# Two-layer conditioned network with gated FFNs, state-space mixer and attention

A Trainium2 kernel in Tile, and a series of changes to it. Each change is traced through the code, then its result is given.

Each of two layers runs a gated feed-forward block, a mixer made of a state-space scan and latent attention, and a second feed-forward block. Weights arrive by DMA into `raw` tiles, and `split` turns most of them into a high and a low part on ScalarE and on VectorE or GpSimdE, so that `mm3` forms a near-fp32 product from three matmuls into one PSUM bank. In `ffn` the `while` loop keeps at most 13 `mid` tiles live: it fills 13, consumes a chunk of `FCH`, and fills again. Steps of `ada_steps` are woven in through `tick`, and the state-space output work is passed into the attention phase. Tile pools with a fixed slot count per tag hold the on-chip buffers, and semaphores generated from the recorded accesses order the engines.

## The inputs

The reference program's inputs, by name, type and shape:

~~~text
x_prompt: float32 [1, 512, 1024]
x_sample: float32 [8, 4, 1024]
c_prompt: float32 [1, 1024]
c_sample: float32 [8, 1024]
cache_ckv: float32 [2, 160, 128, 256]
cache_kr: float32 [2, 160, 128, 64]
state_ssm_re: float32 [2, 8, 64, 64]
state_ssm_im: float32 [2, 8, 64, 64]
page_table: int32 [8, 16]
ada_w: float32 [2, 1024, 9216]
ada_b: float32 [2, 9216]
norm_ffn1: float32 [2, 1024]
ffn1_up: float32 [2, 1024, 5632]
ffn1_down: float32 [2, 2816, 1024]
norm_mix: float32 [2, 1024]
w_in: float32 [2, 1024, 3776]
q_norm: float32 [2, 384]
w_uq: float32 [2, 384, 1536]
kv_norm: float32 [2, 256]
w_uk: float32 [2, 256, 8, 128]
w_uv: float32 [2, 256, 8, 128]
ssm_a_re: float32 [2, 64, 64]
ssm_a_im: float32 [2, 64, 64]
ssm_log_dt: float32 [2, 64]
ssm_b_re: float32 [2, 64, 64, 16]
ssm_b_im: float32 [2, 64, 64, 16]
ssm_c_re: float32 [2, 64, 16, 64]
ssm_c_im: float32 [2, 64, 16, 64]
ssm_d: float32 [2, 1024]
w_glu: float32 [2, 1024, 2048]
w_out: float32 [2, 1024, 1024]
norm_ffn2: float32 [2, 1024]
ffn2_up: float32 [2, 1024, 5632]
ffn2_down: float32 [2, 2816, 1024]
final_norm: float32 [1024]
~~~

## The kernel

This version passes the check below. Parts that the changes do not touch are left out, as marked.

~~~python
from contextlib import ExitStack
import concourse.bass as bass
import concourse.tile as tile
from concourse import mybir
from concourse.masks import make_identity
F32 = mybir.dt.float32
F32R = mybir.dt.float32r
I32 = mybir.dt.int32
AF = mybir.ActivationFunctionType
ALU = mybir.AluOpType
PSUM = bass.MemoryType.PSUM
DRAM = bass.MemoryType.DRAM
P = 128
D = 1024
KD = 8
NPR = 512
NSM = 32
NT = NPR + NSM
HN = NT // 2
HP = (HN, NPR - HN)
DFF = 2816
NFF = 22
FCH = ((0, 6), (6, 14), (14, 22))
NMID = 13
EPS = 1e-6
DEPTH = 2
class Net:
    def __init__(self, ctx, tc, t):
        self.ctx, self.tc, self.nc, self.t = ctx, tc, tc.nc, t
        pool = lambda name, bufs, **k: ctx.enter_context(tc.tile_pool(name=name, bufs=bufs, **k))
        self.cst = pool("cst", 1)
        self.rawp = pool("rawp", 4)
        self.whl = pool("whl", 12)
        self.hp = pool("hp", 8)
        self.fillers = []
        self.xn = 0
        self.share = True
        self.tmp = pool("tmp", 2)
        self.ps = pool("ps", 8, space=PSUM)
        self.nsplit = 0
        self.ps_n = 0
    def psum(self, tag="ps", dt=F32):
        return self.ps.tile([P, 512], dt, tag=tag, name=tag)
    def raw(self, src, n):
        r = self.rawp.tile([P, 1024], F32, tag="raw", name="raw")
        self.nc.sync.dma_start(out=r[:, :n], in_=src)
        return r
    def split(self, r, n):
        nc = self.nc
        hi = self.whl.tile([P, 1024], F32R, tag="whl", name="whi")
        lo = self.whl.tile([P, 1024], F32R, tag="whl", name="wlo")
        nc.scalar.copy(hi[:, :n], r[:, :n])
        e = nc.gpsimd if self.nsplit % 2 and self.share else nc.vector
        self.nsplit += 1
        e.tensor_sub(lo[:, :n], r[:, :n], hi[:, :n].bitcast(F32))
        return hi, lo
    def unit(self, src, n):
        return self.split(self.raw(src, n), n)
    def mm3(self, out, w, c0, m, rhs, first, last):
        nc = self.nc
        wh, wl = w
        rh, rl = rhs
        s = slice(c0, c0 + m)
        nc.tensor.matmul(out, wh[:, s], rh, start=first, stop=False)
        nc.tensor.matmul(out, wh[:, s], rl, start=False, stop=False)
        nc.tensor.matmul(out, wl[:, s], rh, start=False, stop=last)
    def setup(self):
        nc, t, cst = self.nc, self.t, self.cst
        self.ident = cst.tile([P, P], F32, tag="ident", name="ident")
        make_identity(nc, self.ident)
        self.ones = cst.tile([P, P], F32, tag="ones", name="ones")
        nc.vector.memset(self.ones, 1.0)
        self.cs = cst.tile([P, KD, 32], F32, tag="cs", name="cs")
        c = self.tmp.tile([P, KD, 32], F32, tag="th", name="c")
        th = self.tmp.tile([P, KD, 32], F32, tag="th", name="cth")
        nc.sync.dma_start(out=c, in_=t["cT"])
        nc.scalar.activation(th, c, AF.Tanh, scale=0.5)
        nc.vector.scalar_tensor_tensor(th, th, 1.0, c, ALU.add, ALU.mult)
        nc.vector.tensor_scalar(self.cs, th, 0.5, None, ALU.mult)
        self.adab = cst.tile([P, DEPTH, 9, KD], F32, tag="adab", name="adab")
        nc.sync.dma_start(out=self.adab, in_=t["ada_b"])
        self.ng = cst.tile([P, DEPTH, 3, KD], F32, tag="ng", name="ng")
        nc.sync.dma_start(out=self.ng, in_=t["norms"])
        self.mod = {}
    def open_x(self, src):
        self.xpool = self.tc.alloc_tile_pool(name=f"x{self.xn}", bufs=1, side="right", reuse_waits="tile")
        self.xn += 1
        self.x = self.xpool.tile([P, KD, NT], F32, tag="x", name="x")
        for k in range(KD):
            self.nc.sync.dma_start(out=self.x[:, k], in_=src[:, k])
    def close_x(self):
        self.xpool.release()
    def tick(self, n=1):
        for _ in range(n):
            while self.fillers:
                try:
                    next(self.fillers[0])
                    break
                except StopIteration:
                    self.fillers.pop(0)
    def flush(self):
        while self.fillers:
            self.tick()
    def ada(self, l, i):
        for _ in self.ada_steps(l, i):
            pass
    def ada_steps(self, l, i):
# ... lines 108 to 116 left out
        e = self.tmp.tile([P, 256], F32, tag="th", name="adae")
# ... lines 118 to 121 left out
        m = self.cst.tile([P, KD, 9], F32, tag=f"mod{i}", name=f"mod{i}", bufs=2)
# ... lines 123 to 135 left out
    def rstd(self, ps, n, inv):
        nc, tmp = self.nc, self.tmp
        v = tmp.tile([P, HN], F32, tag="nv", name="nv", bufs=1)
        y = tmp.tile([P, HN], F32, tag="ny", name="ny")
        a = tmp.tile([P, HN], F32, tag="na", name="na", bufs=1)
# ... lines 141 to 148 left out
    def sumsq_start(self, hf):
        self.ssq = getattr(self, "ssq", {})
        self.ssq[hf] = []
    def norm_sq(self, hf, k):
        nc = self.nc
        c = slice(hf * HN, hf * HN + HN)
        q = self.tmp.tile([P, HN], F32, tag="sq", name="sq")
        nc.scalar.activation(q, self.x[:, k, c], AF.Square)
        if k == 0:
            self.acc = getattr(self, "acc", {})
            self.acc[hf] = self.tmp.tile([P, HN], F32, tag=f"acc{hf}", name=f"acc{hf}", bufs=1)
            nc.gpsimd.tensor_copy(self.acc[hf], q)
        elif k < KD - 1:
            nc.gpsimd.tensor_add(self.acc[hf], self.acc[hf], q)
        else:
            ps = self.psum()
            nc.tensor.matmul(ps[:, :HN], self.ones, self.acc[hf], start=True, stop=False)
            nc.tensor.matmul(ps[:, :HN], self.ones, q, start=False, stop=True)
            return self.rstd(ps[:, :HN], HN, 1.0 / D)
    def norm_h(self, hf, y, l, j):
# ... lines 169 to 173 left out
        for q in range(2):
            hi = self.hp.tile([P, 4, HN], F32R, tag="h", name="hhi")
            lo = self.hp.tile([P, 4, HN], F32R, tag="h", name="hlo")
            t = self.tmp.tile([P, 4, HN], F32, tag="ht", name="ht", bufs=1)
# ... lines 178 to 191 left out
    def norm(self, l, j):
        for hf in range(2):
            for k in range(KD):
                y = self.norm_sq(hf, k)
            self.h[hf] = self.norm_h(hf, y, l, j)
    def hop(self, hf, k):
        hi, lo = self.h[hf][k // 4]
        return hi[:, k % 4], lo[:, k % 4]
    def resid(self, m, hf, ps, g):
        nc = self.nc
        c0, np_ = hf * HN, HP[hf]
        xx = self.x[:, m, c0:c0 + np_]
        nc.vector.scalar_tensor_tensor(xx, ps[:, :np_], g[:, m, 0:1], xx, ALU.mult, ALU.add)
        if np_ < HN:
            s = self.tmp.tile([P, 8, 4], F32, tag="rs", name="rs")
            nc.vector.tensor_mul(s, ps[:, np_:HN].rearrange("p (b t) -> p b t", t=4),
                                 g[:, m, 1:9].unsqueeze(2).to_broadcast([P, 8, 4]))
            xs = self.x[:, m, c0 + np_:c0 + HN]
            nc.vector.tensor_add(xs, xs, s.rearrange("p b t -> p (b t)"))
    def ffn(self, l, j, up, down, pool, spill=None):
        g = self.mod[l, 3 * j + 2] if (l, 3 * j + 2) in self.mod else None
        nc = self.nc
        mid = {}
        def do_up(ms):
            for m in ms:
                wa = self.unit(up[m], D)
                wb = self.unit(up[NFF + m], D)
                mt = pool.tile([P, 2, 2, HN], F32R, tag="mid", name="mid")
                mid[m] = mt
                for hf in range(2):
                    pa, pb = self.psum(), self.psum()
                    for w, ps in ((wa, pa), (wb, pb)):
                        for k in range(KD):
                            self.mm3(ps[:, :HN], w, k * P, P, self.hop(hf, k), k == 0, k == KD - 1)
                    th = self.tmp.tile([P, HN], F32, tag="th", name="th")
                    nc.scalar.activation(th, pa[:, :HN], AF.Tanh, scale=0.5)
                    nc.vector.scalar_tensor_tensor(th, th, 1.0, pa[:, :HN], ALU.add, ALU.mult)
                    nc.vector.tensor_mul(th, th, pb[:, :HN])
                    nc.scalar.copy(mt[:, hf, 0], th)
                    nc.vector.tensor_sub(mt[:, hf, 1], th, mt[:, hf, 0].bitcast(F32))
                self.tick(2)
        def do_down(c, last):
            m0, m1 = FCH[c]
            n = m1 - m0
            g = self.mod[l, 3 * j + 2]
            def one(w, m, hf):
                ps = self.psum()
                for k in range(n):
                    mt = mid[m0 + k]
                    self.mm3(ps[:, :HN], w, k * P, P, (mt[:, hf, 0], mt[:, hf, 1]), k == 0, k == n - 1)
                self.resid(m, hf, ps, g)
                if last:
                    self.norm_tail(hf, m, spill)
            ws = {}
            late = 4 if last else KD
            for m in range(KD):
                ws[m] = self.unit(down[m][:, m0 * P:m1 * P], n * P)
                one(ws[m], m, 0)
                if m < late:
                    one(ws[m], m, 1)
                self.tick(1)
            if last:
                last(0)
                for m in range(late, KD):
                    one(ws[m], m, 1)
                last(1)
        done, live, c = 0, 0, 0
        while done < NFF:
            n = min(NMID - live, NFF - done)
            do_up(range(done, done + n))
            done, live = done + n, live + n
            if c < len(FCH) - 1 and done >= FCH[c][1] and (live == NMID or done == NFF):
                do_down(c, None)
                live -= FCH[c][1] - FCH[c][0]
                c += 1
        self.flush()
        do_down(c, self.after)
    def norm_tail(self, hf, m, spill):
        y = self.norm_sq(hf, m)
        if m == KD - 1:
            self.y[hf] = y
        if spill is not None:
            c = slice(hf * HN, hf * HN + HN)
            self.nc.sync.dma_start(out=spill[:, m, c], in_=self.x[:, m, c])
    def s5_setup(self, pool):
        nc, t = self.nc, self.t
        V = nc.vector
        N = 64
        def new(name, w=N, dt=F32):
            return pool.tile([P, w], dt, tag=f"s5{name}", name=f"s5{name}", bufs=1)
# ... lines 282 to 285 left out
        MAGIC = 12582912.0
        def rnd(out, x, s):
            V.tensor_scalar(out, x, s, MAGIC, ALU.mult, ALU.add)
            V.tensor_scalar(out, out, MAGIC, None, ALU.subtract)
        def poly(out, x, cs):
            V.tensor_scalar(out, x, cs[0], cs[1], ALU.mult, ALU.add)
            for c in cs[2:]:
                V.tensor_mul(out, out, x)
                V.tensor_scalar(out, out, c, None, ALU.add)
        def expo(x, w, nm):
            n, r, o = new(nm + "n", w), new(nm + "r", w), new(nm + "o", w)
# ... lines 297 to 332 left out
        pw = pool.tile([P, 9, 2, N], F32, tag="s5pw", name="s5pw", bufs=1)
# ... lines 334 to 337 left out
        tp = pool.tile([P, 8, N], F32, tag="s5tp", name="s5tp", bufs=1)
        def cmul(out, a, b, k):
            br = b[:, 0].unsqueeze(1).to_broadcast([P, k, N])
            bi = b[:, 1].unsqueeze(1).to_broadcast([P, k, N])
            x = tp[:, :k]
            V.tensor_mul(out[:, :k, 0], a[:, :k, 0], br)
            V.tensor_mul(x, a[:, :k, 1], bi)
            V.tensor_sub(out[:, :k, 0], out[:, :k, 0], x)
            V.tensor_mul(out[:, :k, 1], a[:, :k, 0], bi)
            V.tensor_mul(x, a[:, :k, 1], br)
            V.tensor_add(out[:, :k, 1], out[:, :k, 1], x)
# ... lines 349 to 351 left out
        l1, den, f = new("l1"), new("den"), pool.tile([P, 2, N], F32, tag="s5f", name="s5f", bufs=1)
# ... lines 353 to 365 left out
        fp = pool.tile([P, 8, 2, N], F32, tag="s5fp", name="s5fp", bufs=1)
# ... lines 367 to 370 left out
        sq = pool.tile([P, 2, DEPTH, 64, 10], F32, tag="s5sq", name="s5sq", bufs=1)
        ng = pool.tile([P, 9, N], F32, tag="s5ng", name="s5ng", bufs=1)
        V.tensor_scalar(ng, pw[:, :, 1], -1.0, None, ALU.mult)
        nr = pool.tile([P, 9, N], F32, tag="s5nr", name="s5nr", bufs=1)
# ... lines 375 to 377 left out
        def two(a, b):
            x = pool.tile([P, 2, N], F32, tag="s5two", name="s5two", bufs=3)
            nc.scalar.copy(x[:, 0], a)
            nc.scalar.copy(x[:, 1], b)
            pt = self.psum()
            nc.tensor.transpose(pt[:, :P], x.rearrange("p a q -> p (a q)"), self.ident)
            return pt
# ... lines 385 to 392 left out
        self.lam = self.cst.tile([P, DEPTH, 2, 4, 32], F32, tag="lam", name="lam")
# ... lines 394 to 400 left out
        zt = pool.tile([P, 16, 112], F32, tag="s5z", name="s5z", bufs=1)
# ... lines 402 to 405 left out
    def s5_states(self, l, pool, vh, b):
        nc, t = self.nc, self.t
        F = pool.tile([P, 2, 4, 128], F32, tag="s5F", name="s5F", bufs=1)
        Bt = pool.tile([P, 2, 4, 192], F32, tag="s5B", name="s5B", bufs=1)
        U = pool.tile([P, 2, 4, 72], F32, tag="s5U", name="s5U", bufs=1)
# ... lines 411 to 417 left out
        W = pool.tile([P, 2, 4, 128], F32, tag="s5W", name="s5W", bufs=1)
        t1 = pool.tile([P, 8, 128], F32, tag="s5t", name="s5t", bufs=1)
        Ff, Bf, Wf = (a.rearrange("p h g q -> p (h g) q") for a in (F, Bt, W))
        nc.vector.tensor_mul(t1, Ff, Bf[:, :, 0:128])
        nc.vector.tensor_sub(Wf[:, :, 0:64], t1[:, :, 0:64], t1[:, :, 64:128])
        t2 = pool.tile([P, 8, 128], F32, tag="s5t", name="s5t2", bufs=1)
        nc.vector.tensor_mul(t2, Ff, Bf[:, :, 64:192])
        nc.vector.tensor_add(Wf[:, :, 64:128], t2[:, :, 0:64], t2[:, :, 64:128])
        for q in range(2):
            ps = self.psum()
            pv = ps[:, :288].rearrange("p (i r k) -> p i r k", i=2, r=2)
            for i in range(2):
                for ri in range(2):
                    for gh in range(2):
                        nc.tensor.matmul(pv[64 * gh:64 * gh + 64, i, ri], W[:, gh, 2 * q + i, 64 * ri:64 * ri + 64],
                                         U[:, gh, 2 * q + i], start=True, stop=True)
            nc.scalar.copy(vh[:, :, 4 * b + 2 * q:4 * b + 2 * q + 2, :].rearrange("p r g k -> p g r k"), pv)
    def s5_scan(self, l, pool, vh):
        nc, t = self.nc, self.t
        E = nc.gpsimd
        lam = self.lam[:, l, 0]
        for k in range(1, 64):
            a = pool.tile([P, 2, 32], F32, tag="s5a", name="s5a")
            b = pool.tile([P, 2, 32], F32, tag="s5b", name="s5b")
            E.tensor_mul(a, lam[:, 0:2], vh[:, :, :, k - 1])
            E.tensor_mul(b, lam[:, 2:4], vh[:, ::-1, :, k - 1])
            E.tensor_add(a, a, vh[:, :, :, k])
            E.tensor_add(vh[:, :, :, k], a, b)
        nc.scalar.dma_start(out=self.o["ssm_p"][l], in_=vh[:, :, :, 63])
        h0t = self.tmp.tile([P, 2, 2, 32, 8], F32, tag="ht", name="s5h0", bufs=1)
        h0, tt = h0t[:, 0], h0t[:, 1]
        nc.sync.dma_start(out=h0, in_=t["h0_scan"][l])
        l4 = self.lam[:, l, 1]
        hs = vh[:, :, :, 64:72]
        for r in range(2):
            E.tensor_mul(tt[:, r], l4[:, r].unsqueeze(2).to_broadcast([P, 32, 8]), h0[:, r])
            E.tensor_add(hs[:, r], hs[:, r], tt[:, r])
            E.tensor_mul(tt[:, r], l4[:, 2 + r].unsqueeze(2).to_broadcast([P, 32, 8]), h0[:, 1 - r])
            E.tensor_add(tt[:, r], hs[:, r], tt[:, r])
        nc.scalar.dma_start(out=self.o["ssm_s"][l], in_=tt)
    def s5_out(self, l, pool, vh, b):
        nc, t = self.nc, self.t
        E = nc.gpsimd
        gh, gi = b // 4, (b % 4) * 8
        S = pool.tile([P, 2, 8, 10], F32, tag="s5S", name="s5S")
        C = pool.tile([P, 8, 64], F32, tag="s5C", name="s5C", bufs=1)
        U = self.hp.tile([P, 8, 72], F32, tag="h", name="s5Uo")
        H = pool.tile([P, 8, 72], F32, tag="s5H", name="s5H", bufs=1)
# ... lines 466 to 470 left out
        for ri in range(2):
            nc.scalar.copy(H[64 * ri:64 * ri + 64, :, 9:72], vh[64 * gh:64 * gh + 64, ri, gi:gi + 8, 0:63])
        W2 = self.hp.tile([P, 8, 9, 16], F32, tag="h", name="s5W2")
        t1 = self.hp.tile([P, 8, 9, 16], F32, tag="h", name="s5t1")
# ... lines 475 to 477 left out
        E.tensor_mul(W2, s0, C[:, :, 0:16].unsqueeze(2).to_broadcast(bc))
        E.tensor_mul(t1, s1, C[:, :, 16:32].unsqueeze(2).to_broadcast(bc))
        E.tensor_add(W2, W2, t1)
        Bs = pool.tile([P, 8, 32], F32, tag="s5Bs", name="s5Bs", bufs=1)
        t2 = pool.tile([P, 8, 16], F32, tag="s5t3", name="s5t3", bufs=1)
        E.memset(Bs[:, :, 16:32], 0.0)
        E.tensor_mul(Bs[:, :, 0:16], S[:, 0, :, 9:10].to_broadcast([P, 8, 16]), C[:, :, 32:48])
        E.tensor_mul(t2, S[:, 1, :, 9:10].to_broadcast([P, 8, 16]), C[:, :, 48:64])
        E.tensor_add(Bs[:, :, 0:16], Bs[:, :, 0:16], t2)
        pk = self.psum()
        kv = pk[:, :256].rearrange("p (q w) -> p q w", q=2)
# ... lines 489 to 493 left out
        K = pool.tile([P, 2, 128], F32, tag="s5K", name="s5K", bufs=1)
# ... lines 495 to 501 left out
        W3 = self.hp.tile([P, 8, 128], F32, tag="h", name="s5W3")
# ... lines 503 to 506 left out
        Y = pool.tile([P, 8, 72], F32, tag="s5Y", name="s5Y", bufs=1)
# ... lines 508 to 518 left out
    def s5_act(self, l, pool):
        nc = self.nc
        z = [[(self.hp.tile([P, 4, HN], F32R, tag="h", name="zhi"), self.hp.tile([P, 4, HN], F32R, tag="h", name="zlo"))
              for q in range(2)] for hf in range(2)]
        for b in range(8):
            y = pool.tile([P, 8, 72], F32, tag="s5y", name="s5y")
            w = pool.tile([P, 8, 72], F32, tag="s5w", name="s5w")
# ... lines 526 to 531 left out
            for hf in range(2):
                hi, lo = z[hf][b // 4]
                for dst, src in (((0, 256), w[:, 4 * hf:4 * hf + 4, 8:72]), ((256, 272), w[:, 2 * hf:2 * hf + 2, 0:8])):
                    h = hi[:, b % 4, dst[0]:dst[1]].rearrange("p (t k) -> p t k", t=src.shape[1])
                    o = lo[:, b % 4, dst[0]:dst[1]].rearrange("p (t k) -> p t k", t=src.shape[1])
                    nc.scalar.copy(h, src)
                    nc.vector.tensor_sub(o, src, h.bitcast(F32))
        return z
    def rope(self, ps, hf, dst, pool):
        nc = self.nc
        c = slice(hf * HN, hf * HN + HN)
        t2 = self.tmp.tile([P, HN], F32, tag="sq", name="rt2")
        for a, b in ((0, 1), (1, 0), (2, 3), (3, 2)):
            nc.vector.tensor_mul(t2[32 * a:32 * a + 32], ps[32 * b:32 * b + 32, :HN], self.rsin[32 * a:32 * a + 32, c])
        t1 = self.tmp.tile([P, HN], F32, tag="th", name="rt1")
        nc.vector.tensor_mul(t1, ps[:, :HN], self.rcos[:, c])
        nc.vector.tensor_add(dst, t1, t2)
    def split2(self, hi, lo, src):
        self.nc.scalar.copy(hi, src)
        self.nc.vector.tensor_sub(lo, src, hi.bitcast(F32))
    def proj(self, w, m0):
        out = []
        for hf in range(2):
            ps = self.psum()
            for k in range(KD):
                self.mm3(ps[:, :HN], w, k * P, P, self.hop(hf, k), k == 0, k == KD - 1)
            out.append(ps)
        return out
    def small_norm(self, raw, nk, width):
        nc = self.nc
        ys = []
        for hf in range(2):
            c = slice(hf * HN, hf * HN + HN)
            ps = self.psum()
            for k in range(nk):
                q = self.tmp.tile([P, HN], F32, tag="sq", name="sqs")
                nc.scalar.activation(q, raw[:, k, c], AF.Square)
                nc.tensor.matmul(ps[:, :HN], self.ones, q, start=k == 0, stop=k == nk - 1)
            ys.append(self.rstd(ps[:, :HN], HN, 1.0 / width))
        return ys
    def mixer(self, l):
        nc, t, tc = self.nc, self.t, self.tc
        with ExitStack() as ctx:
            pool = lambda c, name, bufs: c.enter_context(tc.tile_pool(name=f"{name}{l}", bufs=bufs, reuse_waits="tile"))
            self.whl = pool(ctx, "whlm", 8)
            self.share = False
            sm = pool(ctx, "sm", 1)
            qn = sm.tile([P, 8, NSM], F32, tag="qn", name="qn")
            qr = sm.tile([P, 2, 8, 8, 4], F32, tag="qr", name="qr")
            nc.gpsimd.memset(qr[64:128, 0], 0.0)
            nc.gpsimd.memset(qr[0:64, 1], 0.0)
            cks = sm.tile([P, 2, NSM], F32, tag="cks", name="cks")
            krs = sm.tile([P, NSM], F32, tag="krs", name="krs")
            with ExitStack() as cat:
                vh = pool(cat, "vh", 1).tile([P, 2, 32, 72], F32, tag="vh", name="vh")
                ck = pool(cat, "ck", 1)
                ckh = ck.tile([P, 2, NPR], F32R, tag="ckh", name="ckh")
                ckl = ck.tile([P, 2, NPR], F32R, tag="ckl", name="ckl")
                krh = ck.tile([P, NPR], F32R, tag="krh", name="krh")
                krl = ck.tile([P, NPR], F32R, tag="krl", name="krl")
                cqh = ck.tile([P, 3, NT], F32R, tag="cqh", name="cqh")
                cql = ck.tile([P, 3, NT], F32R, tag="cql", name="cql")
                with ExitStack() as c:
                    self.w_in(l, pool(c, "p1", 2), ckh, ckl, krh, krl, cqh, cql, cks, krs, vh)
                with ExitStack() as c:
                    so = pool(c, "so", 1)
                    self.attn_prompt(l, pool(c, "at", 2), ckh, ckl, krh, krl, cqh, cql, qn, qr,
                                     lambda b: self.s5_out(l, so, vh, b))
            with ExitStack() as c:
                mxp = pool(c, "mx", 8)
                mix = [[mxp.tile([P, 4, HN], F32R, tag="mx", name="mx") for _ in range(2)] for _ in range(4)]
                ym = mxp.tile([P, 3, 8, NSM], F32, tag="ym", name="ym", bufs=1)
                with ExitStack() as c2:
                    gl = pool(c2, "gl", 2)
                    with ExitStack() as c3:
                        z = self.s5_act(l, pool(c3, "sa", 2))
                    with ExitStack() as c3:
# ... lines 609 to 612 left out
    def w_in(self, l, pool, ckh, ckl, krh, krl, cqh, cql, cks, krs, vh):
# ... lines 614 to 616 left out
        for m in range(8):
            ut = pool.tile([P, 8, 80], F32, tag="ut", name="ut")
            nc.gpsimd.memset(ut[:, 0:4, 0:8], 0.0)
            nc.gpsimd.memset(ut[:, 4:8, 72:80], 0.0)
            for hf, ps in enumerate(self.proj(self.unit(wi[6 + m], D), m)):
                np_ = HP[hf]
# ... lines 623 to 630 left out
            for r in range(8):
                nc.sync.dma_start(out=us[r, m], in_=ut[:, r])
            if m % 4 == 3 and m > 3:
                for b in range(8):
                    self.s5_states(l, pool, vh, b)
        self.s5_scan(l, pool, vh)
        raw = pool.tile([P, 3, NT], F32, tag="craw", name="kvraw", bufs=1)
        for m in range(2):
            for hf, ps in enumerate(self.proj(self.unit(wi[m], D), m)):
                nc.scalar.copy(raw[:, m, hf * HN:hf * HN + HN], ps[:, :HN])
        for hf, y in enumerate(self.small_norm(raw, 2, 256)):
            for m in range(2):
                x = raw[:, m, hf * HN:hf * HN + HN]
                nc.vector.scalar_tensor_tensor(x, x, g_kv[:, m:m + 1], y, ALU.mult, ALU.mult)
        self.split2(ckh, ckl, raw[:, 0:2, 0:NPR])
        nc.vector.tensor_copy(cks, raw[:, 0:2, NPR:])
        nc.sync.dma_start(out=self.o["ckv"][l], in_=raw[:, 0:2])
        kr = self.tmp.tile([P, NT], F32, tag="ht", name="kr", bufs=1)
        for hf, ps in enumerate(self.proj(self.unit(wi[2], D), 2)):
            self.rope(ps, hf, kr[:, hf * HN:hf * HN + HN], pool)
        self.split2(krh, krl, kr[:, 0:NPR])
        nc.vector.tensor_copy(krs, kr[:, NPR:])
        nc.sync.dma_start(out=self.o["kr"][l], in_=kr[0:64])
        cq = pool.tile([P, 3, NT], F32, tag="craw", name="cqraw", bufs=1)
        for m in range(3):
# ... lines 656 to 662 left out
        for m in range(16):
            for hf, ps in enumerate(self.proj(self.unit(wi[14 + m], D), m)):
                gt = self.tmp.tile([P, HN], F32, tag="th", name="gt")
                nc.scalar.activation(gt, ps[:, :HN], AF.Tanh, scale=0.5)
                nc.sync.dma_start(out=self.gscr[l, m, :, hf * HN:hf * HN + HN], in_=gt)
    def attn_prompt(self, l, pool, ckh, ckl, krh, krl, cqh, cql, qn, qr, between):
        nc, t = self.nc, self.t
        scale = 192.0 ** -0.5
        def q_tile(w, c0):
            out = []
            for hf in range(2):
                ps = self.psum()
                for k in range(3):
                    s = slice(hf * HN, hf * HN + HN)
                    self.mm3(ps[:, :HN], w, c0 + k * P, P, (cqh[:, k, s], cql[:, k, s]), k == 0, k == 2)
                out.append(ps)
            return out
        for h in range(8):
            if h % 4 == 0:
                wv = self.unit(t["w_uv"][l, h // 4], D)
                V = []
                for st in range(4):
# ... lines 685 to 692 left out
                    v = self.hp.tile([P, 2, 512], F32R, tag="h", name="v")
# ... lines 694 to 697 left out
            if h % 2 == 0:
                wn = self.unit(t["w_uqn"][l, h // 2], 768)
                rh = pool.tile([P, 2, NPR], F32R, tag="rh", name="rh", bufs=1)
                for hf, ps in enumerate(q_tile(wr, 384 * (h // 2 % 2))):
                    r = self.tmp.tile([P, HN], F32, tag="rr", name="rr", bufs=1)
# ... lines 703 to 705 left out
                    if np_ < HN:
                        for z in range(2):
                            for dup in range(2):
                                nc.vector.tensor_copy(qr[64 * dup:64 * dup + 64, dup, :, h + z],
                                                      r[64 * z:64 * z + 64, np_:].rearrange("p (b t) -> p b t", t=4))
            qt = pool.tile([P, 2, NPR], F32R, tag="qt", name="qt", bufs=1)
            for hf, ps in enumerate(q_tile(wn, 384 * (h % 2))):
# ... lines 713 to 717 left out
            kt = pool.tile([P, 2, NPR], F32R, tag="kt", name="kt", bufs=1)
# ... lines 719 to 724 left out
            for qb in range(4):
# ... lines 726 to 728 left out
                for i, (a, b) in enumerate(((0, 0), (0, 1), (1, 0))):
                    nc.tensor.matmul(s[:, :n], qt[:, a, qs], kt[:, b, :n], start=i == 0, stop=False)
                for a, b in ((0, krh), (0, krl), (1, krh)):
                    nc.tensor.matmul(s[:, :n], rh[rp, a, qs], b[rp, :n], start=False, stop=False)
                nc.tensor.matmul(s[:, qs], self.identr, self.maskr, start=False, stop=True)
                st = self.tmp.tile([P, 4], F32, tag="st", name="st", bufs=4)
                nc.vector.tensor_reduce(st[:, 0:1], s[:, :n], mybir.AxisListType.X, ALU.max)
                nc.vector.tensor_scalar(st[:, 1:2], st[:, 0:1], -scale, None, ALU.mult)
                p = pool.tile([P, n], F32, tag=f"p{qb}", name=f"p{qb}", bufs=1)
                nc.scalar.activation(p, s[:, :n], AF.Exp, bias=st[:, 1:2], scale=scale, accum_out=st[:, 2:3])
# ... lines 739 to 742 left out
            gt = pool.tile([P, NPR], F32, tag="ga", name="ga", bufs=1)
            nc.sync.dma_start(out=gt, in_=self.gscr[l, h, :, :NPR])
            for st in range(4):
# ... lines 746 to 749 left out
                x = pool.tile([P, 2, n], F32R, tag=f"pt{st}", name=f"pt{st}", bufs=1)
# ... lines 751 to 757 left out
    def attn_sample(self, l, pool, qn, qr, cks, krs, ym):
        nc, t = self.nc, self.t
        scale = 192.0 ** -0.5
        ql = pool.tile([P, 2, 8, 8, 4], F32, tag="ql", name="ql")
# ... lines 762 to 770 left out
        cn = pool.tile([NSM, 256], F32, tag="cn", name="cn")
# ... lines 772 to 775 left out
        ol = pool.tile([P, 2, 8, 8, 4], F32, tag="ol", name="ol")
        for bg in range(2):
            S = pool.tile([P, 2080], F32, tag="S", name="S")
            for pc4 in range(4):
                ps = self.psum()
                for c2 in range(2):
                    po = ps[:, 256 * c2:256 * c2 + 256]
                    for j in range(4):
                        b = 4 * bg + j
                        T = pool.tile([P, 2, 320], F32, tag="strm", name="T", bufs=8)
# ... lines 786 to 802 left out
            st = self.tmp.tile([P, 4], F32, tag="st", name="st", bufs=4)
# ... lines 804 to 807 left out
            PT = []
            for q in range(4):
                PT.append(pool.tile([P, 4, P], F32, tag="PT", name="PT", bufs=3))
# ... lines 811 to 817 left out
            pn = pool.tile([NSM, P], F32, tag="pn", name="pn")
            nc.vector.tensor_copy(pn, tp[:NSM, :P])
            o = self.psum()
            for c2 in range(8):
                for j in range(4):
                    b = 4 * bg + j
                    N = pool.tile([P, 2, 256], F32, tag="strm", name="N", bufs=8)
# ... lines 825 to 831 left out
            os_ = pool.tile([P, 256], F32, tag="os", name="os")
# ... lines 833 to 847 left out
    def page(self, out, src, b, j):
        nc = self.nc
        with ExitStack() as c:
            if len(self.paged) >= 12:
                c.enter_context(self.tc.issue_after(self.paged[-12]))
            r = nc.sync.value_load(self.pt[0:1, 16 * b + j:16 * b + j + 1], min_val=0, max_val=src.shape[0] - 1)
        i = nc.sync.dma_start(out=out, in_=src[bass.ds(r, 1)].rearrange("o p f -> (o p) f"))
        self.paged.append(i.ins if hasattr(i, "ins") else i)
    def page_rows(self, out, l, b, j):
        self.nc.gpsimd.indirect_dma_start(
            out=out, out_offset=None, in_=self.t["cache"].rearrange("l n p f -> (l n p) f"),
            in_offset=bass.IndirectOffsetOnAxis(ap=self.idx[l][:, 16 * b + j:16 * b + j + 1], axis=0))
    def glu(self, l, pool, z, mix, ym):
        nc, t = self.nc, self.t
        for m in range(8):
            wa = self.unit(t["w_glu"][l, m], D)
            wb = self.unit(t["w_glu"][l, 8 + m], D)
            ya = pool.tile([P, NPR], F32, tag="ya", name="ya")
            gb = pool.tile([P, NPR], F32, tag="gb", name="gb")
            nc.sync.dma_start(out=ya, in_=self.gscr[l, m, :, :NPR])
            nc.sync.dma_start(out=gb, in_=self.gscr[l, 8 + m, :, :NPR])
            for hf in range(2):
                pa, pb = self.psum(), self.psum()
# ... lines 871 to 874 left out
                th = self.tmp.tile([P, HN], F32, tag="th", name="gth")
                nc.scalar.activation(th, pb[:, :HN], AF.Tanh, scale=0.25)
                nc.vector.scalar_tensor_tensor(th, th, 1.0, pa[:, :HN], ALU.add, ALU.mult)
                dst = gb.rearrange("p (k r) -> p r k", r=8)[:, 4 * hf:4 * hf + 4]
                nc.vector.scalar_tensor_tensor(dst, dst, 1.0, th[:, 0:256].rearrange("p (r k) -> p r k", r=4), ALU.add, ALU.mult)
                nc.vector.tensor_copy(ym[:, 2, m].rearrange("p (b r) -> p r b", r=4)[:, 2 * hf:2 * hf + 2],
                                      th[:, 256:].rearrange("p (r b) -> p r b", r=2))
            nc.vector.scalar_tensor_tensor(gb, gb, 0.25, ya, ALU.mult, ALU.add)
            for hf in range(2):
                hi, lo = mix[2 * hf + m // 4]
                n = HP[hf]
                self.split2(hi[:, m % 4, :n], lo[:, m % 4, :n], gb[:, hf * HN:hf * HN + n])
        nc.vector.scalar_tensor_tensor(ym[:, 1], ym[:, 1], 1.0, ym[:, 2], ALU.add, ALU.mult)
        nc.vector.scalar_tensor_tensor(ym[:, 0], ym[:, 1], 0.25, ym[:, 0], ALU.mult, ALU.add)
        for q in range(2):
            hi, lo = mix[2 + q]
            self.split2(hi[:, :, HP[1]:], lo[:, :, HP[1]:], ym[:, 0, 4 * q:4 * q + 4])
    def w_out(self, l, mix):
        t = self.t
# ... lines 894 to 896 left out
        def one(m, hf):
            ps = self.psum()
            for k in range(KD):
                hi, lo = mix[2 * hf + k // 4]
                self.mm3(ps[:, :HN], ws[m], k * P, P, (hi[:, k % 4], lo[:, k % 4]), k == 0, k == KD - 1)
            self.resid(m, hf, ps, g)
            self.norm_tail(hf, m, None)
        for m in range(KD):
            ws[m] = self.unit(t["w_out"][l, m], D)
            one(m, 0)
            if m < late:
                one(m, 1)
        self.after(0)
        for m in range(late, KD):
            one(m, 1)
        self.after(1)
    def consts(self):
        nc, t, cst = self.nc, self.t, self.cst
        def load(name, shape, dt=F32):
            x = cst.tile(shape, dt, tag="c_" + name, name="c_" + name)
            nc.sync.dma_start(out=x, in_=t[name])
            return x
# ... lines 919 to 926 left out
        pf = self.tmp.tile([P, P], I32, tag="th", name="pf")
        io = self.tmp.tile([P, 1], I32, tag="st", name="io", bufs=4)
        idx = cst.tile([P, P], I32, tag="idx", name="idx")
# ... lines 930 to 934 left out
        for l in range(1, DEPTH):
            x = cst.tile([P, P], I32, tag=f"idx{l}", name=f"idx{l}")
            nc.vector.tensor_scalar(x, idx, float(l * t["cache"].shape[1] * P), None, ALU.add)
            self.idx.append(x)
        m = self.tmp.tile([P, P], F32, tag="th", name="cm")
        nc.sync.dma_start(out=m, in_=t["maskc"])
        self.identr = cst.tile([P, P], F32R, tag="identr", name="identr")
        self.maskr = cst.tile([P, P], F32R, tag="maskr", name="maskr")
        nc.scalar.copy(self.identr, self.ident)
        nc.scalar.copy(self.maskr, m)
    def scratch(self):
        dr = self.ctx.enter_context(self.tc.tile_pool(name="dr", bufs=1, space=DRAM))
        new = lambda name, shape: dr.tile(shape, F32, tag=name, name=name)
        self.fscr = [new(f"fscr{l}", [8, 64, 128]) for l in range(DEPTH)]
        self.sscr = new("sscr", [DEPTH, 2, P, 64, 10])
        self.kscr = [new(f"kscr{l}", [64, 16, 240]) for l in range(DEPTH)]
        self.uscr = [new(f"uscr{l}", [P, 64, 80]) for l in range(DEPTH)]
        self.yscr = [new(f"yscr{l}", [D, 8, 72]) for l in range(DEPTH)]
        self.gscr = new("gscr", [DEPTH, 16, P, NT])
        self.xscr = [new(f"xscr{l}", [P, KD, NT]) for l in range(DEPTH)]
    def final(self, hf):
        nc = self.nc
        c = slice(hf * HN, hf * HN + HN)
        for k in range(KD):
            o = self.tmp.tile([P, HN], F32, tag="th", name="fo")
            nc.vector.scalar_tensor_tensor(o, self.x[:, k, c], self.fing[:, k:k + 1], self.y[hf], ALU.mult, ALU.mult)
            nc.sync.dma_start(out=self.o["y"][:, k, c], in_=o)
    def run(self, o):
        t, tc = self.t, self.tc
        self.o = o
        self.h, self.y = {}, {}
        self.paged = []
        self.scratch()
        self.setup()
        with tc.tile_pool(name="s5s", bufs=1, reuse_waits="tile") as pool:
            self.s5_setup(pool)
        self.open_x(t["xT"])
        self.ada(0, 0)
        self.ada(0, 1)
        self.norm(0, 0)
        self.consts()
        def to_h(l, j):
            def f(hf):
                self.h[hf] = self.norm_h(hf, self.y[hf], l, j)
            return f
        todo = [self.ada_steps(l, i) for l in range(DEPTH) for i in range(9)][2:]
        for l in range(DEPTH):
            for half in range(2):
                n = (7, 5, 4, 0)[2 * l + half]
                self.fillers, todo = todo[:n], todo[n:]
                with tc.tile_pool(name=f"fw{l}{half}", bufs=12, reuse_waits="tile") as w, \
                     tc.tile_pool(name=f"fm{l}{half}", bufs=NMID, reuse_waits="tile") as pool:
                    self.whl, self.share = w, True
                    if half == 0:
                        self.after = to_h(l, 1)
                        self.ffn(l, 0, t["up1"][l], t["dn1"][l], pool, self.xscr[l])
                    else:
                        self.after = to_h(l + 1, 0) if l + 1 < DEPTH else self.final
                        self.ffn(l, 2, t["up2"][l], t["dn2"][l], pool)
                if half == 0:
                    self.close_x()
                    self.after = to_h(l, 2)
                    self.mixer(l)
        self.close_x()
_OUTS = [("y", (128, 8, 544)), ("ckv", (2, 128, 2, 544)), ("kr", (2, 64, 544)),
         ("ssm_p", (2, 128, 2, 32)), ("ssm_s", (2, 128, 2, 32, 8))]
def _constants(np):
    half = 32
    pos = np.concatenate([np.arange(NPR), 2048 + np.tile(np.arange(4), 8)]).astype(np.float32)
    inv = np.power(10000.0, -np.arange(half) / half).astype(np.float32)
    ang = (pos[:, None] * inv[None, :]).astype(np.float32)
    cos, sin = np.cos(ang).astype(np.float32).T, np.sin(ang).astype(np.float32).T
    rcos = np.concatenate([cos] * 4)
    rsin = np.concatenate([-sin, sin, -sin, sin])
    q = np.arange(128)
    maskc = np.where(q[None, :] > q[:, None], np.float32(-1e30), np.float32(0))
    masks = np.full((128, 2, 32), -1e30, np.float32)
    for bg in range(2):
# ... lines 1013 to 1020 left out
def _layout(i, np):
    L = DEPTH
    def tiles(w):
        l, k, m = w.shape
        return w.reshape(l, k // P, P, m // P, P).transpose(0, 3, 2, 1, 4).reshape(l, m // P, P, k)
# ... lines 1026 to 1068 left out
def _results(r, np):
    y, ckv, kr, sp, ss = r
    L = DEPTH
    y = y.transpose(2, 1, 0).reshape(NT, D)
    ckv = ckv.transpose(0, 3, 2, 1).reshape(L, NT, 256)
    kr = kr.transpose(0, 2, 1)
    sp = sp.reshape(L, 2, 64, 2, 32).transpose(3, 0, 1, 4, 2).reshape(2, L, 1, 64, 64)
    ss = ss.reshape(L, 2, 64, 2, 32, 8).transpose(3, 0, 5, 1, 4, 2).reshape(2, L, 8, 64, 64)
    out = (y[:NPR].reshape(1, NPR, D), y[NPR:].reshape(8, 4, D),
           ckv[:, :NPR].reshape(L, 1, NPR, 256), kr[:, :NPR].reshape(L, 1, NPR, 64), sp[0], sp[1],
           ckv[:, NPR:].reshape(L, 8, 4, 256), kr[:, NPR:].reshape(L, 8, 4, 64), ss[0], ss[1])
    return tuple(np.ascontiguousarray(v) for v in out)
def kernel(**inputs):
    import numpy as np
    import concourse.bacc as bacc
    from concourse.bass_utils import run_bass_kernel_spmd
    nc = bacc.Bacc("TRN2", target_bir_lowering=False, num_devices=1)
    arrays = _layout(inputs, np)
    t = {k: nc.dram_tensor(f"in_{k}", v.shape, mybir.dt.from_np(v.dtype), kind="ExternalInput").ap()
         for k, v in arrays.items()}
    o = {k: nc.dram_tensor(f"out_{k}", s, F32, kind="ExternalOutput").ap() for k, s in _OUTS}
    with tile.TileContext(nc) as tc:
        with ExitStack() as ctx:
            Net(ctx, tc, t).run(o)
    r = run_bass_kernel_spmd(nc, [{f"in_{k}": v for k, v in arrays.items()}], core_ids=[0])
    return _results([r.results[0][f"out_{k}"] for k, _ in _OUTS], np)
~~~

## The check

Each version is built for the chip and then run in the instruction-level simulator with its race detector on. The run must end, and the outputs must be finite and agree with the reference within bounds. A version can fail by a data race (a PSUM bank conflict among them), a semaphore race, a deadlock, NaN or inf, wrong values, a read of memory that it has not written, or a refusal by the build. The simulator fills memory that was never written with NaN and refuses most reads of bytes that still belong to an earlier tile. Tile gives a tile its slot at its first write; tiles of one tag take their slots in the order in which the code first writes them, while other ready work may be reordered; a deadlock over slots is found when the kernel is built.

## Change 1, to the kernel above

~~~diff
--- before.py
+++ after.py
@@ -443,7 +443,7 @@
             E.tensor_mul(b, lam[:, 2:4], vh[:, ::-1, :, k - 1])
             E.tensor_add(a, a, vh[:, :, :, k])
             E.tensor_add(vh[:, :, :, k], a, b)
-        nc.scalar.dma_start(out=self.o["ssm_p"][l], in_=vh[:, :, :, 63])
+        nc.gpsimd.dma_start(out=self.o["ssm_p"][l], in_=vh[:, :, :, 63])
         h0t = self.tmp.tile([P, 2, 2, 32, 8], F32, tag="ht", name="s5h0", bufs=1)
         h0, tt = h0t[:, 0], h0t[:, 1]
         nc.sync.dma_start(out=h0, in_=t["h0_scan"][l])
@@ -454,7 +454,7 @@
             E.tensor_add(hs[:, r], hs[:, r], tt[:, r])
             E.tensor_mul(tt[:, r], l4[:, 2 + r].unsqueeze(2).to_broadcast([P, 32, 8]), h0[:, 1 - r])
             E.tensor_add(tt[:, r], hs[:, r], tt[:, r])
-        nc.scalar.dma_start(out=self.o["ssm_s"][l], in_=tt)
+        nc.gpsimd.dma_start(out=self.o["ssm_s"][l], in_=tt)
     def s5_out(self, l, pool, vh, b):
         nc, t = self.nc, self.t
         E = nc.gpsimd
@@ -1087,7 +1087,7 @@
     t = {k: nc.dram_tensor(f"in_{k}", v.shape, mybir.dt.from_np(v.dtype), kind="ExternalInput").ap()
          for k, v in arrays.items()}
     o = {k: nc.dram_tensor(f"out_{k}", s, F32, kind="ExternalOutput").ap() for k, s in _OUTS}
-    with tile.TileContext(nc) as tc:
+    with tile.TileContext(nc, schedule_with_timeline_sim=True) as tc:
         with ExitStack() as ctx:
             Net(ctx, tc, t).run(o)
     r = run_bass_kernel_spmd(nc, [{f"in_{k}": v for k, v in arrays.items()}], core_ids=[0])
~~~

The change issues the two state-output transfers of `s5_scan`, for `ssm_p` and `ssm_s`, from the GpSimd queue instead of the ScalarE queue, and builds the kernel with `schedule_with_timeline_sim=True`. Two things are to be checked: whether the transfer out of `tt` completes before the single `ht` slot is written again as `kr`, and whether the new schedule lets every tile obtain its slot.

`h0t` takes the one `ht` slot when `nc.sync.dma_start(out=h0, in_=t["h0_scan"][l])` writes it, and `tt` is its second half. Its last access is `nc.gpsimd.dma_start(out=self.o["ssm_s"][l], in_=tt)`. `kr` uses the same tag with `bufs=1`, first written by `nc.vector.tensor_add(dst, t1, t2)` in `rope`. Release depends on every access, so that add waits for the transfer. The Trainium skill's DMA page says all 16 engines post +1 after their data on a GpSimd transfer, so the full 16 means it is done. The `ssm_p` transfer reads column 63 of `vh`, while the later adds write columns 64 to 71.

Slots of a tag go out in code order under any schedule. The earliest unscheduled instruction therefore has its inputs and finds only earlier tiles in its way. The diff adds no tile and moves no use. In code order `mid` peaks at 13 of 13, `proj` needs two `whl` and two `ps` slots of eight each, and `kr` follows the last use of `h0t`. The head of the code can therefore advance at these tags, and elsewhere the demand in code order is that of the kernel above.

Verdict: it passes the check.

Result: the version passed the check.

## Change 2, to the kernel above

~~~diff
--- before.py
+++ after.py
@@ -877,7 +877,7 @@
                 nc.vector.scalar_tensor_tensor(th, th, 1.0, pa[:, :HN], ALU.add, ALU.mult)
                 dst = gb.rearrange("p (k r) -> p r k", r=8)[:, 4 * hf:4 * hf + 4]
                 nc.vector.scalar_tensor_tensor(dst, dst, 1.0, th[:, 0:256].rearrange("p (r k) -> p r k", r=4), ALU.add, ALU.mult)
-                nc.vector.tensor_copy(ym[:, 2, m].rearrange("p (b r) -> p r b", r=4)[:, 2 * hf:2 * hf + 2],
+                nc.gpsimd.tensor_copy(ym[:, 2, m].rearrange("p (b r) -> p r b", r=4)[:, 2 * hf:2 * hf + 2],
                                       th[:, 256:].rearrange("p (r b) -> p r b", r=2))
             nc.vector.scalar_tensor_tensor(gb, gb, 0.25, ya, ALU.mult, ALU.add)
             for hf in range(2):
@@ -983,8 +983,8 @@
                 n = (7, 5, 4, 0)[2 * l + half]
                 self.fillers, todo = todo[:n], todo[n:]
                 with tc.tile_pool(name=f"fw{l}{half}", bufs=12, reuse_waits="tile") as w, \
-                     tc.tile_pool(name=f"fm{l}{half}", bufs=NMID, reuse_waits="tile") as pool:
-                    self.whl, self.share = w, True
+                     tc.tile_pool(name=f"fm{l}{half}", bufs=13, reuse_waits="tile") as pool:
+                    self.whl = w
                     if half == 0:
                         self.after = to_h(l, 1)
                         self.ffn(l, 0, t["up1"][l], t["dn1"][l], pool, self.xscr[l])
~~~

The change moves the copy into `ym[:, 2, m]` in `glu` to GpSimd, writes the `fm` pool's buffer count as 13, and stops setting `self.share` to `True` before each `ffn`. Two things are to be checked: whether the vector reads of `ym[:, 2]` and the reuse of `th` wait for the GpSimd copy, and whether `split` writes a correct `lo` whatever value `self.share` keeps.

Each GpSimd copy reads `th[:, 256:]`, 16 columns of an SBUF tile, and writes 16 of the 32 columns of `ym[:, 2, m]`. Two halves over eight `m` make 16 copies, which fill `ym[:, 2]`. The reader after the loop is `nc.vector.scalar_tensor_tensor(ym[:, 1], ym[:, 1], 1.0, ym[:, 2], ALU.add, ALU.mult)`, and Tile records the dependency, so VectorE waits on GpSimd's semaphore. Tag `th` has two slots and a release counts the copy, so a later `nc.scalar.activation(th, pb[:, :HN], AF.Tanh, scale=0.25)` cannot overwrite data still being read. The data that the copy reads comes from the earlier vector product.

`__init__` sets `self.share = True` and `mixer` sets it to `False`, so the first `ffn` alternates engines and those after a `mixer` use VectorE. In `split` the flag only chooses `e`. Either engine executes `e.tensor_sub(lo[:, :n], r[:, :n], hi[:, :n].bitcast(F32))` on SBUF operands, and the `wl` matmul in `mm3` waits for that writer. `bufs=13` equals `NMID`, and the loop's peak is 13 live tiles.

Verdict: it passes the check.

Result: the version passed the check.

## Change 3, on top of change 2

~~~diff
--- before.py
+++ after.py
@@ -20,8 +20,7 @@
 HP = (HN, NPR - HN)
 DFF = 2816
 NFF = 22
-FCH = ((0, 6), (6, 14), (14, 22))
-NMID = 13
+FCH = ((0, 8), (8, 16), (16, 22))
 EPS = 1e-6
 DEPTH = 2
 class Net:
@@ -34,7 +33,6 @@
         self.hp = pool("hp", 8)
         self.fillers = []
         self.xn = 0
-        self.share = True
         self.tmp = pool("tmp", 2)
         self.ps = pool("ps", 8, space=PSUM)
         self.nsplit = 0
@@ -50,7 +48,7 @@
         hi = self.whl.tile([P, 1024], F32R, tag="whl", name="whi")
         lo = self.whl.tile([P, 1024], F32R, tag="whl", name="wlo")
         nc.scalar.copy(hi[:, :n], r[:, :n])
-        e = nc.gpsimd if self.nsplit % 2 and self.share else nc.vector
+        e = nc.gpsimd if self.nsplit % 2 else nc.vector
         self.nsplit += 1
         e.tensor_sub(lo[:, :n], r[:, :n], hi[:, :n].bitcast(F32))
         return hi, lo
@@ -212,8 +210,8 @@
         g = self.mod[l, 3 * j + 2] if (l, 3 * j + 2) in self.mod else None
         nc = self.nc
         mid = {}
-        def do_up(ms):
-            for m in ms:
+        def do_up(c):
+            for m in range(*FCH[c]):
                 wa = self.unit(up[m], D)
                 wb = self.unit(up[NFF + m], D)
                 mt = pool.tile([P, 2, 2, HN], F32R, tag="mid", name="mid")
@@ -255,17 +253,13 @@
                 for m in range(late, KD):
                     one(ws[m], m, 1)
                 last(1)
-        done, live, c = 0, 0, 0
-        while done < NFF:
-            n = min(NMID - live, NFF - done)
-            do_up(range(done, done + n))
-            done, live = done + n, live + n
-            if c < len(FCH) - 1 and done >= FCH[c][1] and (live == NMID or done == NFF):
-                do_down(c, None)
-                live -= FCH[c][1] - FCH[c][0]
-                c += 1
+        do_up(0)
+        do_up(1)
+        do_down(0, None)
+        do_up(2)
+        do_down(1, None)
         self.flush()
-        do_down(c, self.after)
+        do_down(2, self.after)
     def norm_tail(self, hf, m, spill):
         y = self.norm_sq(hf, m)
         if m == KD - 1:
@@ -545,7 +539,7 @@
             nc.vector.tensor_mul(t2[32 * a:32 * a + 32], ps[32 * b:32 * b + 32, :HN], self.rsin[32 * a:32 * a + 32, c])
         t1 = self.tmp.tile([P, HN], F32, tag="th", name="rt1")
         nc.vector.tensor_mul(t1, ps[:, :HN], self.rcos[:, c])
-        nc.vector.tensor_add(dst, t1, t2)
+        nc.gpsimd.tensor_add(dst, t1, t2)
     def split2(self, hi, lo, src):
         self.nc.scalar.copy(hi, src)
         self.nc.vector.tensor_sub(lo, src, hi.bitcast(F32))
@@ -574,7 +568,6 @@
         with ExitStack() as ctx:
             pool = lambda c, name, bufs: c.enter_context(tc.tile_pool(name=f"{name}{l}", bufs=bufs, reuse_waits="tile"))
             self.whl = pool(ctx, "whlm", 8)
-            self.share = False
             sm = pool(ctx, "sm", 1)
             qn = sm.tile([P, 8, NSM], F32, tag="qn", name="qn")
             qr = sm.tile([P, 2, 8, 8, 4], F32, tag="qr", name="qr")
@@ -643,13 +636,13 @@
                 x = raw[:, m, hf * HN:hf * HN + HN]
                 nc.vector.scalar_tensor_tensor(x, x, g_kv[:, m:m + 1], y, ALU.mult, ALU.mult)
         self.split2(ckh, ckl, raw[:, 0:2, 0:NPR])
-        nc.vector.tensor_copy(cks, raw[:, 0:2, NPR:])
+        nc.gpsimd.tensor_copy(cks, raw[:, 0:2, NPR:])
         nc.sync.dma_start(out=self.o["ckv"][l], in_=raw[:, 0:2])
         kr = self.tmp.tile([P, NT], F32, tag="ht", name="kr", bufs=1)
         for hf, ps in enumerate(self.proj(self.unit(wi[2], D), 2)):
             self.rope(ps, hf, kr[:, hf * HN:hf * HN + HN], pool)
         self.split2(krh, krl, kr[:, 0:NPR])
-        nc.vector.tensor_copy(krs, kr[:, NPR:])
+        nc.gpsimd.tensor_copy(krs, kr[:, NPR:])
         nc.sync.dma_start(out=self.o["kr"][l], in_=kr[0:64])
         cq = pool.tile([P, 3, NT], F32, tag="craw", name="cqraw", bufs=1)
         for m in range(3):
@@ -706,7 +699,7 @@
                     if np_ < HN:
                         for z in range(2):
                             for dup in range(2):
-                                nc.vector.tensor_copy(qr[64 * dup:64 * dup + 64, dup, :, h + z],
+                                nc.gpsimd.tensor_copy(qr[64 * dup:64 * dup + 64, dup, :, h + z],
                                                       r[64 * z:64 * z + 64, np_:].rearrange("p (b t) -> p b t", t=4))
             qt = pool.tile([P, 2, NPR], F32R, tag="qt", name="qt", bufs=1)
             for hf, ps in enumerate(q_tile(wn, 384 * (h % 2))):
~~~

The change regroups `FCH` into chunks of 8, 8 and 6, replaces the `ffn` loop with a fixed order of `do_up` and `do_down`, removes `share`, and moves several adds and copies to GpSimd. Two things are to be checked: whether the `mid` tiles written before `do_down(0, None)` fit the pool's 13 slots, and whether the GpSimd copies into `qr` keep their partitions and ordering.

`do_up(0)` and `do_up(1)` cover m = 0 to 15, so sixteen `mid` tiles are first written, by `nc.scalar.copy(mt[:, hf, 0], th)`, ahead of `do_down(0, None)` in the code. The pool has `bufs=13`. Only the matmuls of `do_down` finish a `mid` tile, so m = 0 to 12 fill the slots and m = 13 waits.

`do_down(0, None)` cannot be reordered forward. The two halves of m = 13 each keep a `th` tile until the copy into `mt`, which occupies both `th` slots. For m = 14 and 15, `pa` and `pb` over two halves are eight `ps` tiles, each kept until its `th` has consumed it, and `ps` has eight slots. `do_down` asks for `ps` after those eight and gets none. So `mid[13]` waits for `do_down`, `do_down` for `ps`, `ps` for `th`, and `th` for `mid[13]`.

The `qr` copies name 64 partitions on each side, and the Trainium skill's SBUF page gives each operand its own start address. Tile orders `r` and `qr`. The circle closes in the first `ffn`, so the build deadlocks.

Verdict: it deadlocks.

Result: the version deadlocked.

~~~text
DeadlockException: Deadlock detected!
Tile mid_2597 (needed by I-2652, InstTensorCopy from kernel.py::228) is waiting for a slot of tag 'mid' (without tag= or offset=, a tile's tag is its name) of pool 'fm00' (bufs=13); all of that tag's slots are held by mid_1061, mid_1198, mid_1344, mid_1482, mid_1619, mid_1756, mid_1901, mid_2039, mid_2176, mid_2313, mid_2459, mid_786, mid_924.
Tile th_2785 (needed by I-2786, InstActivation from kernel.py::225) is waiting for a slot of tag 'th' (without tag= or offset=, a tile's tag is its name) of pool 'tmp' (bufs=2); all of that tag's slots are held by th_2648, th_2704.
[cut]
~~~

## Change 4, on top of change 1

~~~diff
--- before.py
+++ after.py
@@ -545,7 +545,7 @@
             nc.vector.tensor_mul(t2[32 * a:32 * a + 32], ps[32 * b:32 * b + 32, :HN], self.rsin[32 * a:32 * a + 32, c])
         t1 = self.tmp.tile([P, HN], F32, tag="th", name="rt1")
         nc.vector.tensor_mul(t1, ps[:, :HN], self.rcos[:, c])
-        nc.vector.tensor_add(dst, t1, t2)
+        nc.gpsimd.tensor_add(dst, t1, t2)
     def split2(self, hi, lo, src):
         self.nc.scalar.copy(hi, src)
         self.nc.vector.tensor_sub(lo, src, hi.bitcast(F32))
@@ -574,7 +574,6 @@
         with ExitStack() as ctx:
             pool = lambda c, name, bufs: c.enter_context(tc.tile_pool(name=f"{name}{l}", bufs=bufs, reuse_waits="tile"))
             self.whl = pool(ctx, "whlm", 8)
-            self.share = False
             sm = pool(ctx, "sm", 1)
             qn = sm.tile([P, 8, NSM], F32, tag="qn", name="qn")
             qr = sm.tile([P, 2, 8, 8, 4], F32, tag="qr", name="qr")
~~~

The change moves the final add of `rope` to GpSimd and removes `self.share = False` from `mixer`, so `split` there alternates its subtraction between GpSimd and VectorE. Two things are to be checked: whether the GpSimd subtractions, queued among the work of `s5_scan` and `s5_out`, always release the 8 `whlm` slots, and whether `t1` and `t2` keep their `th` and `sq` slots until the GpSimd add has read them.

`split` takes two `whl` tiles. Its GpSimd subtraction reads `r` and `hi`, both written earlier in the code, and the matmuls that free the pair come later. The scan reads `vh` and `lam`, also earlier data, and only ready work is placed ahead on the GpSimd queue, so no data wait points forward. Slots of a tag go out in code order, so the earliest unissued instruction meets only earlier tiles. Choosing an engine adds no tile: in `w_in` one unit is live, 2 of 8 slots, and in `glu` `wa` and `wb` take 4 of 8.

`t1` holds a `th` slot and `t2` a `sq` slot, two slots per tag, and VectorE writes all 128 partitions of both. Release counts `nc.gpsimd.tensor_add(dst, t1, t2)`, so a later `th` or `sq` tile waits for that read. Every operand of the `kr` adds is in SBUF. The first add also waits for the `ht` slot, freed by the `ssm_s` transfer, which that queue has already issued. `split2` and the output transfer wait for both adds, and the copy to `krs` for the second, which writes the columns it reads.

Verdict: it passes the check.

Result: the version passed the check.
